# A change to a kernel

A Trainium2 kernel in raw Bass. Each change is traced through the code before it is run; then its result is given, and at the end why.

## The inputs

From the reference program:

~~~python
D_MODEL = 1024
BATCH = 1
SEQ = 256
DEPTH = 1
DEC_BATCH = 8
DEC_SEQ = 1
PAST_LEN = 256
PAGE_SIZE = 128
H_A = 4
DK_A = 128
DV_A = 128
W_A = H_A * DV_A
HGRN_CHUNK = 64
H_B = 4
DK_B = 64
DV_B = 2 * DK_B
QK_B = H_B * 2 * DK_B
W_B = H_B * DV_B
Q_BLOCK = 128
NEG_INF = -1e30
N_EXPERTS = 32
TOP_K = 4
D_FF = D_MODEL
SWIGLU_LIMIT = 7.0
SWIGLU_ALPHA = 1.702
MOE_BLOCK = 128
EPS = 1e-6
IN_SPLITS = (W_A, 2 * W_A, 3 * W_A, 4 * W_A, 4 * W_A + QK_B, 4 * W_A + 2 * QK_B,
             4 * W_A + 2 * QK_B + W_B, 4 * W_A + 2 * QK_B + W_B + D_MODEL)
D_IN = 4 * W_A + 2 * QK_B + W_B + 2 * D_MODEL
kernel_name = 'hgrn2_diffattn_moe_decoder_step'
~~~

The reference program's inputs, by name, type and shape:

~~~text
x_prompt: float32 [1, 256, 1024]
x_sample: float32 [8, 1, 1024]
cache_k: float32 [1, 20, 128, 4, 128]
cache_v: float32 [1, 20, 128, 4, 128]
state_hgrn: float32 [1, 8, 4, 128, 128]
page_table: int32 [8, 2]
c_prompt: float32 [1, 1024]
c_sample: float32 [8, 1024]
w_mod: float32 [1, 1024, 6144]
b_mod: float32 [1, 6144]
g_pre_mix: float32 [1, 1024]
g_post_mix: float32 [1, 1024]
g_pre_ffn: float32 [1, 1024]
g_post_ffn: float32 [1, 1024]
w_in: float32 [1, 1024, 5632]
hgrn_lb: float32 [2, 512]
g_hgrn: float32 [1, 4, 128]
lam_q1: float32 [1, 64]
lam_k1: float32 [1, 64]
lam_q2: float32 [1, 64]
lam_k2: float32 [1, 64]
g_subln: float32 [1, 128]
w_proj_a: float32 [1, 512, 1024]
w_proj_b: float32 [1, 512, 1024]
w_out: float32 [1, 1024, 1024]
w_router: float32 [1, 1024, 32]
b_router: float32 [1, 32]
w_gate_up: float32 [1, 32, 1024, 2048]
b_gate_up: float32 [1, 32, 2048]
w_down: float32 [1, 32, 1024, 1024]
b_down: float32 [1, 32, 1024]
~~~

## The kernel

This version passes the check below. Parts that the changes do not touch are left out, as marked.

~~~python
from contextlib import ExitStack
import numpy as np
import concourse.bass as bass
from concourse import mybir
F32 = mybir.dt.float32
BF16 = mybir.dt.bfloat16
I32 = mybir.dt.int32
U32 = mybir.dt.uint32
ALU = mybir.AluOpType
ACT = mybir.ActivationFunctionType
AX = mybir.AxisListType.X
P = 128
D = 1024
KC = D // P
TP = 256
NS = 8
T = TP + NS
NCH = 3
H = 4
DV = 128
W = H * DV
CHUNK = 64
NHC = TP // CHUNK
PAGE = 128
NPG = 2
PAST = NPG * PAGE
E = 32
TOPK = 4
M = 64
MAXB = E + T * TOPK // M
LIMIT = 7.0
ALPHA = 1.702
EPS = 1e-6
LAM_INIT = 0.2
NEG = -1e30
SLOT = 2048
D_IN = 5632
CONST_WIDTHS = [("ident", 128), ("ones", 128), ("tri", 128), ("iota_slot", M), ("iota_e", E),
                ("causal", 128), ("bias", H * 384), ("scan", T), ("sbias", PAST + 1), ("pair", 32),
                ("selp", 128), ("sels", NS), ("maps", 2), ("lamc", 2), ("onehot_e", E)]
CONST = {}
# ... lines 42 to 45 left out
NCONST = _at
def constants():
    c = np.zeros((P, NCONST), np.float32)
    def put(name, a):
        at, w = CONST[name]
        c[: a.shape[0], at:at + w] = a
# ... lines 52 to 55 left out
    put("iota_slot", np.tile(np.arange(M), (P, 1)))
    put("iota_e", np.tile(np.arange(E), (P, 1)))
    put("causal", ((p[:, None] // CHUNK == p[None, :] // CHUNK) & (p[:, None] <= p[None, :])))
    slopes = 2.0 ** (-8.0 * np.arange(1, H + 1) / H)
    bias = np.zeros((P, H, 384))
    for h in range(H):
        for lo, q0, n in ((0, 0, 128), (128, 128, 256)):
# ... lines 63 to 65 left out
    put("scan", np.tile((np.arange(T) % CHUNK != 0) & (np.arange(T) < TP), (P, 1)))
# ... lines 67 to 75 left out
IN_ORDER = [4, 5, 6, 0, 1, 2, 3, 7, 8, 9, 10]
IN_NAMES = {0: [f"aq{j}" for j in range(4)], 1: [f"af{j}" for j in range(4)], 2: ["va0", "va1", "vas"],
# ... lines 78 to 81 left out
UNITS = [("mod", 0, k) for k in range(KC)]
_mods = [("mod", g, k) for g in (1, 2) for k in range(KC)]
for _u in IN_ORDER:
    for _half in range(2):
        UNITS.append(("in", _u, _half))
        UNITS += _mods[:2]
        _mods = _mods[2:]
UNITS += [("pb", 0), ("pb", 1), ("pa", 0), ("pa", 1)] + [("wo", q) for q in range(4)]
UNIT_AT = {u: n for n, u in enumerate(UNITS)}
AUX_ORDER = ["vt", "mt0"] + [f"xt{k}" for k in range(KC)] + """
    qs tok0 tok1 toks qb0 qb1 qb2 qb3 vbs sc00 sc01 sc10 sc11 sc20 sc21 sc30 sc31
    pt0 pt1 qb4 pt2 qb5 pt3 qb6 ob0 qb7 ob1 ss ob2 ob3 kt0 kt1 pd as0 as1
    kv0 vas kv1 kks kv2 ou00 ou01 kv3 mt1 ou10 ou11 oa0 oa1 oa2 oa3 ou20 ou21 ou30 ou31 mt2
    nb0 nb1 nb2 na0 na1 na2 g1p0 g1p1 g1s0 g1s1""".split()
AUX_ORDER += ([f"h2t{k}" for k in range(KC)] + [f"h2r{c}{i}" for c in range(NCH) for i in range(2)]
              + ["rt0", "rt1", "rt2", "pos", "g2p0", "g2p1", "g2s0", "g2s1"])
AUX = {n: i for i, n in enumerate(AUX_ORDER)}
PROJ_ORDER = [n for u in IN_ORDER for n in IN_NAMES[u]]
PROJ = {n: i for i, n in enumerate(PROJ_ORDER)}
NPROJ = len(PROJ_ORDER)
def build(nc, a, o):
    ctx = ExitStack()
    with ctx:
        def sb(name, shape, dt=F32):
            return ctx.enter_context(nc.sbuf_tensor(name, shape, dt))
        sems = {}
        def S(name):
            if name not in sems:
                sems[name] = ctx.enter_context(nc.semaphore(name))
            return sems[name]
# ... lines 112 to 119 left out
        G = sb("G", [P, 2, D])
        va = sb("va", [P, 2, W])
        vas = sb("vas", [NS, W])
# ... lines 123 to 125 left out
        agT = sb("agT", [P, H, T])
# ... lines 127 to 139 left out
        ybuf = nc.dram_tensor("ybuf", (MAXB * M, D), F32, kind="Internal").ap()
        PB = [ctx.enter_context(nc.psum_tensor(f"PB{i}", [P, 512], F32)) for i in range(8)]
        def C(name, rows=P):
            at, w = CONST[name]
            return cst[0:rows, at:at + w]
        ident = C("ident")
        def late_tile(i, n=H * T):
            return late[:, i * H * T:i * H * T + n]
        AQ, FG, LN, GC, KK, KD, ET, OA, OB = (
            late_tile(i).rearrange("p (h t) -> p h t", h=H) for i in range(9))
        base = 9 * H * T
        SA = late[:, base:base + NHC * W].rearrange("p (c h v) -> p c h v", c=NHC, h=H)
        S0 = late[:, base + 2048:base + 4096].rearrange("p (s b v) -> p s b v", s=2, b=NS)
        QT = late[:, base + 4096:base + 4096 + H * T].rearrange("p (h t) -> p h t", h=H)
        at = base + 4096 + H * T
        KT_ = late[:, at:at + H * T].rearrange("p (h t) -> p h t", h=H)
        ET_rows = late_tile(6, 2 * W).rearrange("p (c n) -> p c n", c=2)
        A_rows = wide[:, 0:2 * W].rearrange("p (c h t) -> p c h t", c=2, h=H)
        def pr(h):
            return gates[:, h * 384:(h + 1) * 384]
# ... lines 160 to 163 left out
        eps = sb("eps", [P, 1])
        VTs = sb("VTs", [P, 72])
        AQf, FGf, LNf, GCf, KKf, KDf, ETf, OAf, OBf = (late_tile(i) for i in range(9))
# ... lines 167 to 171 left out
        vpg = G[:, :, :].rearrange("p s (g n) -> p s g n", g=NPG)
# ... lines 173 to 180 left out
        VT = sb("VT", [P, P])
        VC, VG1, VG2, VLB, VGA, VGB, NV = 0, 72, 80, 88, 96, 100, 101
# ... lines 183 to 203 left out
        assert at <= 640, at
        def sv(n, lo=0, hi=None, rows=P, r0=0):
            s, w = sm[n]
            return small[r0:rows, s + lo:s + (w if hi is None else hi)]
# ... lines 208 to 219 left out
        def slot(i):
            return ring[:, i * SLOT:(i + 1) * SLOT] if i < 4 else late[:, (i - 4) * SLOT:(i - 3) * SLOT]
        def aux(name):
            return PB[5 + AUX[name] % 3]
        rows_of = [P, P, NS]
        def after_unit(n):
            u = UNITS[n]
            if u[0] == "mod":
                return "mod_used", KC * u[1] + u[2] + 1
            if u[0] == "in":
                names = IN_NAMES[u[1]]
                if u[2] == 1:
                    return "proj_full", PROJ[names[-1]] + 1
                return ("proj_full", PROJ[names[1]] + 1) if len(names) == 4 else ("tok_half", 1 if u[1] == 6 else 2)
            if u[0] in ("pb", "pa"):
                return "merge_full", (KC if u[0] == "pa" else 0) + 4 * (u[1] + 1)
            return "yo_full", NCH
# ... lines 237 to 259 left out
            def load_expert(e, u):
                one = slice(e, e + 1) if isinstance(e, int) else bass.ds(e, 1)
                if u < 8:
                    src = a["w_gate_up"][0, one, u * P:(u + 1) * P, :]
                    src = src.rearrange("e p n -> p (e n)")
                    dst = slot(u)
                else:
                    src = a["w_down"][0, one, (u - 8) * 2 * P:(u - 7) * 2 * P, :]
                    src = src.rearrange("e (k p) n -> p (e k) n", p=P)
                    dst = slot(u).rearrange("p (k n) -> p k n", k=2)
                sp.dma_start(dst, src).then_inc(S(f"w{u}_landed"), 16)
# ... lines 271 to 286 left out
        def _(pool):
# ... lines 288 to 309 left out
            pool.wait_ge(S("pg_loaded"), 16)
            def pages(b, dst, cache, sem):
                for g in range(NPG):
                    page = pool.value_load(pgt[0:1, b * NPG + g:b * NPG + g + 1], min_val=0,
                                           max_val=a["cache_k"].shape[1] - 1)
                    src = a[cache][0, bass.ds(page, 1), :, :, :].rearrange("a p h n -> p (a h n)")
                    pool.dma_start(dst[:, b % 2, g, :], src).then_inc(S(f"{sem}{b % 2}_loaded"), 16)
            pool.wait_ge(S("hT_ready"), 1)
            for b in range(NS):
                if b >= 2:
                    pool.wait_ge(S("k_used"), b - 1)
                pages(b, kpg, "cache_k", "k")
            pages(0, vpg, "cache_v", "v")
            pages(1, vpg, "cache_v", "v")
            def next_values(lo):
                for b in (lo, lo + 1):
                    pool.wait_ge(S("v_used"), b - 1)
                    pages(b, vpg, "cache_v", "v")
            for h in range(H):
                pool.wait_ge(S("s0_ready"), h + 1)
                pool.dma_start(st_out[h], S0[:, h % 2, :, :]).then_inc(S(f"s0_{h % 2}_stored"), 16)
                if h == 0:
                    pool.wait_ge(S("state_ready"), 1)
                    pool.dma_start(o[4][0, 0].rearrange("h k v -> k h v"), SA[:, NHC - 1, :, :]).then_inc(S("st_stored"), 16)
                if h + 2 < H:
                    pool.wait_ge(S(f"s0_{h % 2}_stored"), 16)
                    pool.wait_ge(S("osa_used"), h + 1)
                    pool.dma_start(S0[:, h % 2, :, :], st_in[h + 2]).then_inc(S(f"s0_{h % 2}_loaded"), 16)
                if h >= 1:
                    next_values(2 * h)
            pool.wait_ge(S("tab_ready"), 1)
            pool.wait_ge(S("cst_loaded"), 16)
            at, _w = CONST["onehot_e"]
            pool.tensor_copy(sel[:, :], cst[0:96, at:at + 1].to_broadcast([96, M])).then_inc(S("sel_ready"), 1)
            with pool.Fori(1, E) as e:
                first = pool.value_load(tab[0:1, bass.ds(e, 1)], min_val=0, max_val=MAXB)
                pool.wait_ge(S("y_done"), first)
                pool.tensor_copy(sel[:, :], cst[0:96, bass.ds(e + at, 1)].to_broadcast([96, M])).then_inc(S("sel_ready"), 1)
            pool.wait_ge(S("y_all_stored"), 1)
# ... lines 349 to 358 left out
        def _(pe):
            def begin(name):
                if AUX[name] >= 3:
                    pe.wait_ge(S("aux_free"), AUX[name] - 2)
                return aux(name)
            def full(mm):
                mm.then_inc(S("aux_full"), 1)
            def unit(*key):
                n = UNIT_AT[key]
                pe.wait_ge(S(f"piece{n % 4}_landed"), 16 * (n // 4 + 1))
                return slot(n % 4)
            def tr(out, in_, n=P):
                return pe.transpose(out, in_, ident[0:n, 0:n])
            pe.wait_ge(S("small_loaded"), 16 * 8)
            full(tr(begin("vt")[:, 0:NV], vrows[0:NV, :], NV))
            def mod_part(g, k):
                if k == 0:
                    if g:
                        pe.wait_ge(S("mod_free"), g)
                    else:
                        pe.wait_ge(S("cT_ready"), 1)
                w = unit("mod", g, k)
                for j in range(4):
                    mm = pe.matmul(PB[4][32 * j:32 * j + 32, :], cT[:, k, :], w[:, j * 512:(j + 1) * 512],
                                   start=(k == 0), stop=(k == KC - 1))
                mm.then_inc(S("mod_used"), 1)
            mods = [(g, k) for g in (1, 2) for k in range(KC)]
            def two_mods():
                for _ in range(min(2, len(mods))):
                    mod_part(*mods.pop(0))
            def mod_cols(name, g):
                pe.wait_ge(S("mod_free"), g + 1)
                bank = begin(name)
                for q in range(4):
                    mm = tr(bank[:, q * P:(q + 1) * P], mod[:, g, q * P:(q + 1) * P])
                full(mm)
            def proj_bank(name):
                i = PROJ[name]
                if i >= 4:
                    pe.wait_ge(S("proj_free"), i - 3)
                return PB[i % 4]
            def in_T(u, *between):
                for j, name in enumerate(IN_NAMES[u]):
                    w = unit("in", u, j // 2)
                    bank = proj_bank(name)
                    for k in range(KC):
                        mm = pe.matmul(bank[:, 0:T], w[:, k * 256 + (j % 2) * P:k * 256 + (j % 2 + 1) * P], hT[:, k, :],
                                       start=(k == 0), stop=(k == KC - 1))
                    mm.then_inc(S("proj_full"), 1)
                    if j % 2:
                        two_mods()
                    if between:
                        for step in between[j]:
                            step[0](*step[1:])
            def in_tok(u, *between):
                names = IN_NAMES[u]
                banks = [proj_bank(n) for n in names]
                for half in range(2):
# ... lines 417 to 425 left out
                    for j in range(2):
                        for k in range(KC):
                            mm = pe.matmul(banks[2][:, (2 * half + j) * NS:(2 * half + j + 1) * NS],
                                           w[:, k * 256 + j * P:k * 256 + (j + 1) * P],
                                           hT[:, k, TP:T], start=(k == 0), stop=(k == KC - 1))
                    mm.then_inc(S("proj_full" if half else "tok_half"), 1)
                    two_mods()
                    for step in between[3 * half + 2]:
                        step[0](*step[1:])
            def feature_major(prefix, ready, first):
                for k in range(KC):
                    if k == 0:
                        pe.wait_ge(S(ready), 1)
                    bank = begin(f"{prefix}{k}")
                    for c in range(NCH):
                        n = rows_of[c]
                        mm = tr(bank[:, c * P:c * P + n], first[0:n, c, k * P:(k + 1) * P], n)
                    full(mm)
            def keys_to_rows(c):
                bank = begin(f"kt{c}")
                pe.wait_ge(S("hg_k2"), 1)
                for h in range(H):
                    mm = tr(bank[:, h * P:(h + 1) * P], LN[:, h, c * P:(c + 1) * P])
                full(mm)
            def chunk_scores(c):
                bank = begin(f"as{c}")
                pe.wait_ge(S("hg_qk"), 1)
                for h in range(H):
                    mm = pe.matmul(bank[:, h * P:(h + 1) * P], KD[:, h, c * P:(c + 1) * P],
                                   AQ[:, h, c * P:(c + 1) * P], start=True, stop=True)
                full(mm)
            def chunk_update(c):
                bank = begin(f"kv{c}")
                pe.wait_ge(S("k2_rows"), 2)
                pe.wait_ge(S("proj_free"), PROJ["va1"] + 1)
                r = (c % 2) * CHUNK
                for h in range(H):
                    mm = pe.matmul(bank[:, h * P:(h + 1) * P],
                                   ET_rows[r:r + CHUNK, c // 2, h * P:(h + 1) * P],
                                   va[r:r + CHUNK, c // 2, h * P:(h + 1) * P], start=True, stop=True)
                full(mm)
            def out_a(h):
                bank = begin(f"oa{h}")
                pe.wait_ge(S("state_ready"), 1)
                for c in range(2):
                    mm = pe.matmul(bank[:, c * P:(c + 1) * P], va[:, c, h * P:(h + 1) * P],
                                   A_rows[:, c, h, :], start=True, stop=False)
                    for i in range(2):
                        g = 2 * c + i
                        if g:
                            mm = pe.matmul(bank[:, g * CHUNK:(g + 1) * CHUNK], SA[:, g - 1, h, :],
                                           AQ[:, h, g * CHUNK:(g + 1) * CHUNK], start=False, stop=(i == 1))
                full(mm)
            def rows_from(name, src, cols, n):
                bank = begin(name)
                pe.wait_ge(S("proj_free"), PROJ["bq3" if src is QT else "bk3"] + 1)
                if name == "kks":
                    pe.wait_ge(S("kk_ready"), 1)
                for h in range(H):
                    mm = tr(bank[0:n, h * P:(h + 1) * P], src[:, h, cols])
                full(mm)
            def value_rows(name, src):
                bank = begin(name)
                pe.wait_ge(S("proj_free"), PROJ[name] + 1)
                for h in range(H):
                    mm = tr(bank[0:NS, h * P:(h + 1) * P], sv(src, h * NS, (h + 1) * NS))
                full(mm)
            def outer(h):
                for b in range(2):
                    bank = begin(f"ou{h}{b}")
                    pe.wait_ge(S("aux_free"), AUX["kks"] + 1)
                    pe.wait_ge(S("vm_ready"), h + 1)
                    full(pe.matmul(bank[:, :], tok[0:NS, h * P:(h + 1) * P], vm[:, 4 * b:4 * b + 4, :],
                                   start=True, stop=True))
            def out_sample(h):
                pe.wait_ge(S("mod_free"), 3)
                pe.wait_ge(S("s0_ready"), h + 1)
                for b in range(NS):
                    mm = pe.matmul(PB[4][:, h * NS + b:h * NS + b + 1], S0[:, h % 2, b, :],
                                   AQ[:, h, TP + b:TP + b + 1], start=True, stop=True)
                mm.then_inc(S("osa_used"), 1)
            def scores(h, m):
                bank = begin(f"sc{h}{m}")
                pe.wait_ge(S("proj_free"), PROJ["bk3"] + 1)
                q, kk = QT[64 * m:64 * m + 64, h, :], KT_[64 * m:64 * m + 64, h, :]
                pe.matmul(bank[:, 0:P], q[:, 0:P], kk[:, 0:P], start=True, stop=True)
                full(pe.matmul(bank[:, P:3 * P], q[:, P:2 * P], kk[:, 0:2 * P], start=True, stop=True))
            def probs_T(h):
                bank = begin(f"pt{h}")
                pe.wait_ge(S("pd_ready"), h + 1)
                for i in range(3):
                    mm = tr(bank[:, i * P:(i + 1) * P], pr(h)[:, i * P:(i + 1) * P])
                full(mm)
            def out_b(h):
                bank = begin(f"ob{h}")
                pe.wait_ge(S("aux_free"), AUX[f"pt{h}"] + 1)
                pe.wait_ge(S("proj_free"), PROJ["vb1"] + 1)
                v = vb[:, :, h * P:(h + 1) * P]
                pe.matmul(bank[:, 0:P], v[:, 0, :], pr(h)[:, 0:P], start=True, stop=True)
                pe.matmul(bank[:, P:2 * P], v[:, 0, :], pr(h)[:, P:2 * P], start=True, stop=False)
                full(pe.matmul(bank[:, P:2 * P], v[:, 1, :], pr(h)[:, 2 * P:3 * P], start=False, stop=True))
            def query_rows(b):
                bank = begin(f"qb{b}")
                pe.wait_ge(S("aux_free"), AUX["qs"] + 1)
                full(pe.matmul(bank[:, :], ident[0:NS, b:b + 1].to_broadcast([NS, P]), qs_rows[0:NS, :],
                               start=True, stop=True))
            def sample_scores():
                bank = begin("ss")
                pe.wait_ge(S("cst_loaded"), 16)
                pe.wait_ge(S("self_ready"), 1)
                pe.wait_ge(S("k_used"), NS)
                for g in range(NPG):
                    tr(bank[0:64, g * P:(g + 1) * P], sS[:, g, :])
                full(pe.matmul(bank[0:64, PAST:PAST + 1], self_lhs, C("ones")[:, 0:1], start=True, stop=True))
            def sample_probs():
                bank = begin("pd")
                pe.wait_ge(S("pair_ready"), 1)
                for g in range(NPG):
                    pe.matmul(bank[:, g * 32:(g + 1) * 32], sP[:, g * P:(g + 1) * P], sC, start=True, stop=True)
                full(pe.matmul(bank[:, 64:96], sPb, sC, start=True, stop=True))
            def sample_values(b):
                pe.wait_ge(S("mod_free"), 3)
                pe.wait_ge(S("aux_free"), AUX["pd"] + 1)
                pe.wait_ge(S(f"v{b % 2}_loaded"), 32 * (b // 2 + 1))
                for h in range(H):
                    for g in range(NPG):
                        mm = pe.matmul(PB[4][:, 64 + h * NS + b:65 + h * NS + b], vpg[:, b % 2, g, h * P:(h + 1) * P],
                                       sD[:, g * 32 + b * H + h:g * 32 + b * H + h + 1],
                                       start=(g == 0), stop=(g == NPG - 1))
                mm.then_inc(S("v_used"), 1)
            for k in range(KC):
                mod_part(0, k)
            mod_cols("mt0", 0)
            feature_major("xt", "xn_ready", xn)
            pe.wait_ge(S("hT_ready"), 1)
            in_T(4)
            in_T(5)
            in_tok(6, [(rows_from, "qs", QT, slice(TP, T), NS)],
                   [(rows_from, "tok0", KT_, slice(0, P), P)],
                   [(rows_from, "tok1", KT_, slice(P, 2 * P), P)],
                   [(rows_from, "toks", KT_, slice(TP, T), NS), (query_rows, 0)],
                   [(query_rows, 1)], [(query_rows, 2)])
            in_T(0, [(query_rows, 3), (value_rows, "vbs", "vbT")], [(scores, 0, 0)], [(scores, 0, 1)], [(scores, 1, 0)])
            in_T(1, [(scores, 1, 1)], [(scores, 2, 0)], [(scores, 2, 1)], [(scores, 3, 0)])
            in_tok(2, [(scores, 3, 1)], [(probs_T, 0)], [(probs_T, 1)], [(query_rows, 4)], [(probs_T, 2)],
                   [(query_rows, 5)])
            in_T(3, [(probs_T, 3), (query_rows, 6)], [(out_b, 0), (query_rows, 7)], [(out_b, 1), (sample_scores,)],
                 [(out_b, 2), (out_b, 3)])
            in_T(7, [(keys_to_rows, 0), (keys_to_rows, 1)], [(sample_probs,)], [(chunk_scores, 0)], [(chunk_scores, 1)])
            in_T(8, [(chunk_update, 0), (value_rows, "vas", "vaT")],
                 [(chunk_update, 1), (rows_from, "kks", KK, slice(TP, T), NS)],
                 [(chunk_update, 2), (outer, 0)], [(chunk_update, 3), (mod_cols, "mt1", 1)])
            in_T(9, [(out_sample, 0), (outer, 1)], [(out_a, 0), (out_a, 1)],
                 [(out_sample, 1), (out_a, 2), (out_a, 3), (sample_values, 0), (sample_values, 1)],
                 [(outer, 2), (sample_values, 2), (sample_values, 3)])
            in_T(10, [(out_sample, 2), (outer, 3)], [(sample_values, 4), (sample_values, 5)],
                 [(out_sample, 3), (sample_values, 6), (sample_values, 7)], [(mod_cols, "mt2", 2)])
            for xname, sq, ready in (("b", KDf, "sqb_ready"), ("a", ETf, "sqa_ready")):
                pe.wait_ge(S(ready), 1)
                for i in range(3):
                    full(pe.matmul(begin(f"n{xname}{i}")[:, 0:352], C("ones"), sq[:, i * 352:(i + 1) * 352],
                                   start=True, stop=True))
            def branch(name, src, first):
                for s in range(KC):
                    w = unit(name, s // 4)
                    i = first + s
                    if i >= 4:
                        pe.wait_ge(S("merge_free"), i - 3)
                    for h in range(H):
                        mm = pe.matmul(PB[i % 4][:, 0:T], w[:, h * 512 + (s % 4) * P:h * 512 + (s % 4 + 1) * P],
                                       src[:, h, :], start=(h == 0), stop=(h == H - 1))
                    mm.then_inc(S("merge_full"), 1)
            pe.wait_ge(S("proj_free"), NPROJ)
            pe.wait_ge(S("oF_ready"), 1)
            branch("pb", OB, 0)
            def spread(kind, tile, j0):
                for who, sl, n in (("p", C("selp"), P), ("s", C("sels"), NS)):
                    for i in range(2):
                        j = j0 + i
                        mm = pe.matmul(begin(f"{kind}{who}{i}")[0:n, :], sl[32 * j:32 * j + 32, :],
                                       tile[32 * j:32 * j + 32, :], start=True, stop=True, tile_position=(32 * j, 0))
                        full(mm)
            pe.wait_ge(S("grow_ready"), 2)
            spread("g1", mod[:, 1, :], 0)
            pe.wait_ge(S("oF_ready"), 2)
            branch("pa", OA, KC)
            pe.wait_ge(S("merge_free"), 2 * KC)
# ... lines 613 to 650 left out
            def gather():
                for k in range(KC):
                    for c in range(NCH):
                        mm = pe.matmul(PB[3][:, k * M:(k + 1) * M], xn[:, c, k * P:(k + 1) * P],
                                       mo["Pm"][:, c * M:(c + 1) * M], start=(c == 0), stop=(c == NCH - 1))
                mm.then_inc(S("gathered"), 1)
# ... lines 657 to 701 left out
        def _(act):
            chain = {}
            def do(ins, sem="act_link"):
                chain[sem] = chain.get(sem, 0) + 1
                ins.then_inc(S(sem), 1)
                act.wait_ge(S(sem), chain[sem])
# ... lines 708 to 730 left out
            def bank(name):
                i = PROJ[name]
                act.wait_ge(S("proj_full"), i + 1)
                return PB[i % 4]
            def take(dst, name, j, func=ACT.Copy, **kw):
                do(act.activation(dst[:, j, :], bank(f"{name}{j % 8}")[:, 0:T], func, **kw), "proj_free")
            def prompt_exp(h, m):
                i = 2 * h + m
                act.wait_ge(S("s_ready"), i + 1)
                for q, (lo, hi) in enumerate(((0, P), (P, 3 * P))):
                    c = 2 * i + q
                    s = att[h % 2][:, m, lo:hi]
                    do(act.activation(s, s, ACT.Exp, bias=sv("nm", c, c + 1), accum_out=sv("l", c, c + 1)), "p_ready")
            def take_rows(name, dst, sample):
                for c in range(2):
                    do(act.activation(dst[:, c, :], bank(f"{name}{c}")[:, :], ACT.Copy), "proj_free")
                do(act.activation(sample, bank(f"{name}s")[:, 0:32], ACT.Copy), "proj_free")
# ... lines 748 to 782 left out
            act.wait_ge(S("gd_ready"), 1)
            do(act.activation(LN[:, :, 0:TP], LN[:, :, 0:TP], ACT.Exp))
            do(act.activation(sv("egl").rearrange("p (h c) -> p h c", h=H),
                              GC[:, :, CHUNK - 1:TP:CHUNK], ACT.Exp), "egl_ready")
            for j in range(H):
                take(agT, "ag", j)
            act.wait_ge(S("ss_ready"), 1)
            do(act.activation(sP, sP, ACT.Exp, bias=sv("snm", rows=64), accum_out=sv("sl", rows=64)), "sp_ready")
            do(act.activation(OAf, agT[:, :, :].rearrange("p h t -> p (h t)"), ACT.Sigmoid), "gsig_ready")
            act.wait_ge(S("aux_free"), AUX["ob3"] + 1)
            for j in range(KC):
                take(gaT, "ga", j, ACT.Sigmoid)
            for j in range(KC):
                take(gbT, "gb", j, ACT.Sigmoid)
            act.wait_ge(S("ob_ready"), 1)
            do(act.activation(KDf, OBf, ACT.Square), "sqb_ready")
            act.wait_ge(S("oa_ready"), 1)
            do(act.activation(ETf, OAf, ACT.Square), "sqa_ready")
            for i, ms in enumerate((GCf, LNf)):
                act.wait_ge(S("ms_ready"), i + 1)
                do(act.activation(ms, ms, ACT.Sqrt, bias=eps[:, :]), "hrms_ready")
            for c in range(NCH):
                n = rows_of[c]
                act.wait_ge(S("yo_full"), c + 1)
                for i in range(2):
                    do(act.activation(eqt[0:n, 0:512], PB[2 * (c % 2) + i][0:n, :], ACT.Square,
                                      accum_out=sv("y2", 2 * c + i, 2 * c + i + 1, n)), "y2_ready")
                act.wait_ge(S("y2_summed"), c + 1)
                do(act.activation(sv("rs", c, c + 1, n), sv("rs", c, c + 1, n), ACT.Sqrt, scale=1.0 / D,
                                  bias=eps[0:n, :]), "yrms_ready")
            for c in range(NCH):
                n = rows_of[c]
# ... lines 815 to 823 left out
            act.wait_ge(S("gathered"), 1)
            act.activation(mo["xT"], PB[3][:, :], ACT.Copy).then_inc(S("xT_ready"), 1)
            act.wait_ge(S("tab_ready"), 1)
            nblocks = act.value_load(tab[0:1, E:E + 1], min_val=1, max_val=MAXB)
            with act.Fori(0, nblocks) as b:
                act.wait_ge(S("glu_ready"), b + 1)
                act.activation(mo["sig"], mo["glu"], ACT.Sigmoid, scale=ALPHA).then_inc(S("sig_ready"), 1)
                act.wait_ge(S("gathered"), b + 2)
                act.activation(mo["xT"], PB[3][:, :], ACT.Copy).then_inc(S("xT_ready"), 1)
                act.wait_ge(S("actT_done"), b + 1)
                act.activation(mo["actT"], PB[4][:, :], ACT.Copy).then_inc(S("actT_ready"), 1)
                act.wait_ge(S("y_done"), b + 1)
                act.wait_ge(S("y_stored"), b * 32)
                act.activation(mo["y"], PB[2][:, :], ACT.Copy).then_inc(S("y_free"), 1)
                act.wait_ge(S("y_free"), b + 1)
                for half in range(2):
# ... lines 840 to 863 left out
        def _(dve):
            chain = {}
            def do(ins, sem="dve_link"):
                chain[sem] = chain.get(sem, 0) + 1
                ins.then_inc(S(sem), 1)
                dve.wait_ge(S(sem), chain[sem])
            def bank(name):
                dve.wait_ge(S("aux_full"), AUX[name] + 1)
                return aux(name)
            def ts(out, in_, s1, s2, op0, op1=None, sem="dve_link"):
                do(dve.tensor_scalar(out, in_, s1, s2, op0, op1) if op1 is not None
                   else dve.tensor_scalar(out, in_, s1, None, op0), sem)
            def tt(out, x0, x1, op, sem="dve_link"):
                do(dve.tensor_tensor(out, x0, x1, op), sem)
            def stt(out, x0, s, x1, op0, op1, sem="dve_link"):
                do(dve.scalar_tensor_tensor(out, x0, s, x1, op0, op1), sem)
            def copy(out, in_, sem="dve_link"):
                do(dve.tensor_copy(out, in_), sem)
            do(dve.memset(small[:, :], 0.0))
# ... lines 883 to 903 left out
            def mod_rows(g):
                dve.wait_ge(S("mod_used"), KC * (g + 1))
                if g == 0:
                    dve.wait_ge(S("bmod_loaded"), 64)
                do(dve.tensor_tensor(mod[:, g, :], PB[4][:, :], mod[:, g, :], ALU.add), "mod_free")
            def scale_cols(A, b4, kind, gains):
                src = b4.rearrange("p (q j r) -> p j q r", q=4, j=4)[:, 2 * kind:2 * kind + 2, :, 0:9]
                for j in range(2):
                    g = VT[:, gains + 4 * j:gains + 4 * j + 4].unsqueeze(2).to_broadcast([P, 4, 9])
                    stt(A[:, 4 * j:4 * j + 4, :], src[:, j], 1.0, g, ALU.add, ALU.mult)
            def shift_cols(SH, b4, kind):
                src = b4.rearrange("p (q j r) -> p j q r", q=4, j=4)[:, 2 * kind:2 * kind + 2, :, 0:9]
                for j in range(2):
                    copy(SH[:, 4 * j:4 * j + 4, :], src[:, j])
            def free():
                dve.nop().then_inc(S("aux_free"), 1)
            def modulate(prefix, A, SH):
                for k in range(KC):
                    b = bank(f"{prefix}{k}")
                    ts(hT[:, k, 0:TP], b[:, 0:TP], A[:, k, 0:1], SH[:, k, 0:1], ALU.mult, ALU.add)
                    tt(hT[:, k, TP:T], b[:, TP:T], A[:, k, 1:9], ALU.mult)
                    free()
                tt(hT[:, :, TP:T], hT[:, :, TP:T], SH[:, :, 1:9], ALU.add)
                dve.nop().then_inc(S("hT_ready"), 1)
# ... lines 928 to 951 left out
            mod_rows(1)
            def rows_out(name, dst, ready=None):
                copy(dst, bank(name)[0:dst.shape[0], :])
                free()
                if ready:
                    dve.nop().then_inc(S(ready), 1)
            def query(b):
                q = bank(f"qb{b}")
                dve.wait_ge(S(f"k{b % 2}_loaded"), 32 * (b // 2 + 1))
                tt(prod, kpg[:, b % 2, :, :], q[:, :].unsqueeze(1).to_broadcast([P, NPG, W]), ALU.mult)
                free()
                do(dve.tensor_reduce(sS[:, :, 8 * b:8 * b + 8], prod.rearrange("p g (r d) -> p g r d", d=64),
                                     AX, ALU.add))
                dve.nop().then_inc(S("k_used"), 1)
            def biased(h, m):
                i = 2 * h + m
                b = bank(f"sc{h}{m}")
                at, _w = CONST["bias"]
                s = att[h % 2]
                tt(s[:, m, :], b[:, 0:384], cst[:, at + h * 384:at + (h + 1) * 384], ALU.add)
                free()
                for q, (lo, hi) in enumerate(((0, P), (P, 3 * P))):
                    do(dve.tensor_reduce(sv("nm", 2 * i + q, 2 * i + q + 1), s[:, m, lo:hi], AX, ALU.max, negate=True))
                dve.nop().then_inc(S("s_ready"), 1)
            def difference(h):
                s = att[h % 2]
                dve.wait_ge(S("p_ready"), 4 * h + 4)
                do(dve.reciprocal(sv("r", 4 * h, 4 * h + 4), sv("l", 4 * h, 4 * h + 4)))
                ts(sv("r", 4 * h + 2, 4 * h + 4), sv("r", 4 * h + 2, 4 * h + 4), sv("lam", 4, 5), None, ALU.mult)
                for q, (lo, hi) in enumerate(((0, P), (P, 3 * P))):
                    r0, r1 = sv("r", 4 * h + q, 4 * h + q + 1), sv("r", 4 * h + 2 + q, 4 * h + 3 + q)
                    ts(s[:, 0, lo:hi], s[:, 0, lo:hi], r0, None, ALU.mult)
                    stt(pr(h)[:, lo:hi], s[:, 1, lo:hi], r1, s[:, 0, lo:hi], ALU.mult, ALU.add)
                dve.nop().then_inc(S("pd_ready"), 1)
            def probs(h):
                copy(pr(h), bank(f"pt{h}")[:, 0:384])
                free()
            def out_b(h):
                copy(OB[:, h, 0:TP], bank(f"ob{h}")[:, 0:TP])
                free()
            def out_a(h):
                copy(OA[:, h, 0:TP], bank(f"oa{h}")[:, 0:TP])
                free()
# ... lines 995 to 1080 left out
            def chunk_state(c):
                b = bank(f"kv{c}")
                for h in range(H):
                    kv = b[:, h * P:(h + 1) * P]
                    if c == 0:
                        copy(SA[:, 0, h, :], kv)
                    else:
                        i = h * NHC + c
                        stt(SA[:, c, h, :], SA[:, c - 1, h, :], sv("egl", i, i + 1), kv, ALU.mult, ALU.add)
                free()
            def diagonal(h):
                tt(vm, vas[:, h * P:(h + 1) * P].unsqueeze(1).to_broadcast([NS, NS, P]),
                   ident[0:NS, 0:NS].unsqueeze(2).to_broadcast([NS, NS, P]), ALU.mult, "vm_ready")
            def sample_state(h):
                dve.wait_ge(S(f"s0_{h % 2}_loaded"), 16 * (h // 2 + 1))
                for b2 in range(2):
                    b = bank(f"ou{h}{b2}")
                    for i in range(4):
                        s = 4 * b2 + i
                        stt(S0[:, h % 2, s, :], S0[:, h % 2, s, :], FG[:, h, TP + s:TP + s + 1],
                            b[:, i * P:(i + 1) * P], ALU.mult, ALU.add)
                    free()
                dve.nop().then_inc(S("s0_ready"), 1)
            chunk_state(0)
            copy(vas[:, :], bank("vas")[0:NS, :])
            free()
            diagonal(0)
            chunk_state(1)
            dve.wait_ge(S("zero_stored"), 16)
            copy(tok[0:NS, :], bank("kks")[0:NS, :])
            free()
            chunk_state(2)
            sample_state(0)
            chunk_state(3)
            dve.nop().then_inc(S("state_ready"), 1)
            diagonal(1)
            shift_cols(SH2, bank("mt1"), 1)
            free()
            sample_state(1)
            diagonal(2)
            for h in range(H):
                out_a(h)
            sample_state(2)
            diagonal(3)
            sample_state(3)
            tt(OB[:, :, TP:T], sv("vbT").rearrange("p (h b) -> p h b", h=H),
               sD[:, 64:96].rearrange("p (b h) -> p h b", h=H), ALU.mult)
            dve.wait_ge(S("v_used"), NS)
            tt(OB[:, :, TP:T], OB[:, :, TP:T], PB[4][:, 64:64 + H * NS].rearrange("p (h b) -> p h b", h=H), ALU.add)
            dve.nop().then_inc(S("ob_ready"), 1)
            dve.wait_ge(S("osa_used"), H)
            copy(OA[:, :, TP:T], PB[4][:, 0:H * NS].rearrange("p (h b) -> p h b", h=H))
            dve.nop().then_inc(S("oa_ready"), 1)
            scale_cols(A2, bank("mt2"), 0, VG2)
            free()
            dve.wait_ge(S("gpost_loaded"), 64)
            tt(mod[0:64, 1, :], mod[0:64, 1, :], gpost[0:64, :], ALU.mult, "grow_ready")
            tt(mod[64:128, 2, :], mod[64:128, 2, :], gpost[64:128, :], ALU.mult, "grow_ready")
            ts(sv("gsl"), VT[:, VGB:VGB + 1], 1.0 - LAM_INIT, None, ALU.mult)
            for xname, OT, ms, msf in (("b", OB, GC, GCf), ("a", OA, LN, LNf)):
                for i in range(3):
                    cols = slice(i * 352, (i + 1) * 352)
                    ts(msf[:, cols], bank(f"n{xname}{i}")[:, 0:352], 1.0 / DV, None, ALU.mult)
                    free()
                dve.nop().then_inc(S("ms_ready"), 1)
                dve.wait_ge(S("hrms_ready"), 1 if xname == "b" else 2)
                do(dve.reciprocal(msf, msf))
                for h in range(H):
                    g = VT[:, VGA + h:VGA + h + 1] if xname == "a" else sv("gsl")
                    stt(OT[:, h, :], OT[:, h, :], g, ms[:, h, :], ALU.mult, ALU.mult)
                if xname == "a":
                    tt(OT[:, :, :], OT[:, :, :], agT[:, :, :], ALU.mult)
                dve.nop().then_inc(S("oF_ready"), 1)
            for s in range(KC):
                dve.wait_ge(S("merge_full"), s + 1)
                tt(gbT[:, s, :], gbT[:, s, :], PB[s % 4][:, 0:T], ALU.mult, "merge_free")
            def spread_rows(kind):
                for who, i, n in (("p", 0, P), ("s", 1, NS)):
                    for half in range(2):
                        copy(G[0:n, i, half * 512:(half + 1) * 512], bank(f"{kind}{who}{half}")[0:n, :])
                        free()
            spread_rows("g1")
            for s in range(KC):
# ... lines 1164 to 1244 left out
            with dve.Fori(0, nblocks) as b:
                dve.tensor_scalar(sv("grel"), sv("grel"), float(-M), None, ALU.add).then_inc(S("grel_moved"), 1)
                dve.wait_ge(S("grel_moved"), b + 1)
                dve.tensor_tensor(eq3, iota, g3, ALU.is_equal).then_inc(S("eq_ready"), 1)
# ... lines 1249 to 1252 left out
                dve.wait_ge(S("P_ready"), b + 2)
                dve.tensor_scalar(mo["glu"], PB[0][:, :], LIMIT, None, ALU.min).then_inc(S("glu_ready"), 1)
                dve.tensor_scalar(mo["lin"], PB[1][:, :], LIMIT, -LIMIT, ALU.min, ALU.max).then_inc(S("gu_free"), 1)
                dve.wait_ge(S("glu_ready"), b + 1)
                dve.wait_ge(S("gu_free"), b + 1)
# ... lines 1258 to 1278 left out
_INS = ["x_prompt", "x_sample", "cache_k", "cache_v", "state_hgrn", "page_table", "c_prompt", "c_sample",
# ... lines 1280 to 1282 left out
_OUTS = [(1, TP, D), (NS, 1, D), (1, 1, TP, H, DV), (1, 1, TP, H, DV), (1, 1, H, P, DV),
         (1, NS, 1, H, DV), (1, NS, 1, H, DV), (1, NS, H, P, DV)]
def kernel(**inputs):
# ... lines 1286 to 1291 left out
    for name, v in given.items():
        arrays[f"in_{name}"] = v
        aps[name] = nc.dram_tensor(f"in_{name}", v.shape, mybir.dt.from_np(v.dtype), kind="ExternalInput").ap()
    outs = [nc.dram_tensor(f"out_{i}", s, F32, kind="ExternalOutput").ap() for i, s in enumerate(_OUTS)]
# ... lines 1296 to 1299 left out
~~~

## The check

Each version is built for the chip and then run in the instruction-level simulator with its race detector on. The run must end, and the outputs must be finite and agree with the reference within bounds. A version can fail by a data race, a semaphore race, a deadlock, NaN or inf, wrong values, a read of memory that it has not written, or a refusal by the build. The simulator fills memory that was never written with NaN and refuses most reads of bytes that still belong to an earlier tile.

## Change 1, to the kernel above

~~~diff
--- before.py
+++ after.py
@@ -91,8 +91,8 @@
 AUX_ORDER = ["vt", "mt0"] + [f"xt{k}" for k in range(KC)] + """
     qs tok0 tok1 toks qb0 qb1 qb2 qb3 vbs sc00 sc01 sc10 sc11 sc20 sc21 sc30 sc31
     pt0 pt1 qb4 pt2 qb5 pt3 qb6 ob0 qb7 ob1 ss ob2 ob3 kt0 kt1 pd as0 as1
-    kv0 vas kv1 kks kv2 ou00 ou01 kv3 mt1 ou10 ou11 oa0 oa1 oa2 oa3 ou20 ou21 ou30 ou31 mt2
-    nb0 nb1 nb2 na0 na1 na2 g1p0 g1p1 g1s0 g1s1""".split()
+    kv0 vas kv1 kks kv2 ou00 ou01 kv3 mt1 ou10 ou11 oa0 oa1 oa2 oa3 ou20 ou21 nb0 nb1 nb2 ou30 ou31 mt2
+    na0 na1 na2 g1p0 g1p1 g1s0 g1s1""".split()
 AUX_ORDER += ([f"h2t{k}" for k in range(KC)] + [f"h2r{c}{i}" for c in range(NCH) for i in range(2)]
               + ["rt0", "rt1", "rt2", "pos", "g2p0", "g2p1", "g2s0", "g2s1"])
 AUX = {n: i for i, n in enumerate(AUX_ORDER)}
@@ -321,10 +321,9 @@
                 pages(b, kpg, "cache_k", "k")
             pages(0, vpg, "cache_v", "v")
             pages(1, vpg, "cache_v", "v")
-            def next_values(lo):
-                for b in (lo, lo + 1):
-                    pool.wait_ge(S("v_used"), b - 1)
-                    pages(b, vpg, "cache_v", "v")
+            for b in range(2, NS):
+                pool.wait_ge(S("v_used"), b - 1)
+                pages(b, vpg, "cache_v", "v")
             for h in range(H):
                 pool.wait_ge(S("s0_ready"), h + 1)
                 pool.dma_start(st_out[h], S0[:, h % 2, :, :]).then_inc(S(f"s0_{h % 2}_stored"), 16)
@@ -335,8 +334,6 @@
                     pool.wait_ge(S(f"s0_{h % 2}_stored"), 16)
                     pool.wait_ge(S("osa_used"), h + 1)
                     pool.dma_start(S0[:, h % 2, :, :], st_in[h + 2]).then_inc(S(f"s0_{h % 2}_loaded"), 16)
-                if h >= 1:
-                    next_values(2 * h)
             pool.wait_ge(S("tab_ready"), 1)
             pool.wait_ge(S("cst_loaded"), 16)
             at, _w = CONST["onehot_e"]
@@ -553,6 +550,11 @@
                                        sD[:, g * 32 + b * H + h:g * 32 + b * H + h + 1],
                                        start=(g == 0), stop=(g == NPG - 1))
                 mm.then_inc(S("v_used"), 1)
+            def head_sums(branch, sq):
+                for i in range(3):
+                    bank = begin(f"n{branch}{i}")
+                    pe.wait_ge(S(f"sq{branch}_ready"), 1)
+                    full(pe.matmul(bank[:, 0:352], C("ones"), sq[:, i * 352:(i + 1) * 352], start=True, stop=True))
             for k in range(KC):
                 mod_part(0, k)
             mod_cols("mt0", 0)
@@ -571,20 +573,15 @@
                    [(query_rows, 5)])
             in_T(3, [(probs_T, 3), (query_rows, 6)], [(out_b, 0), (query_rows, 7)], [(out_b, 1), (sample_scores,)],
                  [(out_b, 2), (out_b, 3)])
-            in_T(7, [(keys_to_rows, 0), (keys_to_rows, 1)], [(sample_probs,)], [(chunk_scores, 0)], [(chunk_scores, 1)])
-            in_T(8, [(chunk_update, 0), (value_rows, "vas", "vaT")],
+            in_T(7, [(keys_to_rows, 0), (keys_to_rows, 1)], [(sample_probs,)],
+                 [(chunk_scores, 0), (sample_values, 0), (sample_values, 1)], [(chunk_scores, 1)])
+            in_T(8, [(chunk_update, 0), (value_rows, "vas", "vaT"), (sample_values, 2), (sample_values, 3)],
                  [(chunk_update, 1), (rows_from, "kks", KK, slice(TP, T), NS)],
-                 [(chunk_update, 2), (outer, 0)], [(chunk_update, 3), (mod_cols, "mt1", 1)])
-            in_T(9, [(out_sample, 0), (outer, 1)], [(out_a, 0), (out_a, 1)],
-                 [(out_sample, 1), (out_a, 2), (out_a, 3), (sample_values, 0), (sample_values, 1)],
-                 [(outer, 2), (sample_values, 2), (sample_values, 3)])
-            in_T(10, [(out_sample, 2), (outer, 3)], [(sample_values, 4), (sample_values, 5)],
-                 [(out_sample, 3), (sample_values, 6), (sample_values, 7)], [(mod_cols, "mt2", 2)])
-            for xname, sq, ready in (("b", KDf, "sqb_ready"), ("a", ETf, "sqa_ready")):
-                pe.wait_ge(S(ready), 1)
-                for i in range(3):
-                    full(pe.matmul(begin(f"n{xname}{i}")[:, 0:352], C("ones"), sq[:, i * 352:(i + 1) * 352],
-                                   start=True, stop=True))
+                 [(chunk_update, 2), (outer, 0), (sample_values, 4), (sample_values, 5)], [(chunk_update, 3), (mod_cols, "mt1", 1)])
+            in_T(9, [(out_sample, 0), (outer, 1), (sample_values, 6), (sample_values, 7)], [(out_a, 0), (out_a, 1)],
+                 [(out_sample, 1), (out_a, 2), (out_a, 3)], [(outer, 2), (head_sums, "b", KDf)])
+            in_T(10, [(out_sample, 2), (outer, 3)], [(mod_cols, "mt2", 2)], [(out_sample, 3)], [])
+            head_sums("a", ETf)
             def branch(name, src, first):
                 for s in range(KC):
                     w = unit(name, s // 4)
@@ -793,14 +790,17 @@
             for j in range(KC):
                 take(gaT, "ga", j, ACT.Sigmoid)
             for j in range(KC):
+                if j == 3:
+                    act.wait_ge(S("ob_ready"), 1)
+                    do(act.activation(KDf, OBf, ACT.Square), "sqb_ready")
+                if j == 5:
+                    act.wait_ge(S("ms_ready"), 1)
+                    do(act.activation(GCf, GCf, ACT.Sqrt, bias=eps[:, :]), "hrms_ready")
                 take(gbT, "gb", j, ACT.Sigmoid)
-            act.wait_ge(S("ob_ready"), 1)
-            do(act.activation(KDf, OBf, ACT.Square), "sqb_ready")
             act.wait_ge(S("oa_ready"), 1)
             do(act.activation(ETf, OAf, ACT.Square), "sqa_ready")
-            for i, ms in enumerate((GCf, LNf)):
-                act.wait_ge(S("ms_ready"), i + 1)
-                do(act.activation(ms, ms, ACT.Sqrt, bias=eps[:, :]), "hrms_ready")
+            act.wait_ge(S("ms_ready"), 2)
+            do(act.activation(LNf, LNf, ACT.Sqrt, bias=eps[:, :]), "hrms_ready")
             for c in range(NCH):
                 n = rows_of[c]
                 act.wait_ge(S("yo_full"), c + 1)
@@ -1101,6 +1101,20 @@
                             b[:, i * P:(i + 1) * P], ALU.mult, ALU.add)
                     free()
                 dve.nop().then_inc(S("s0_ready"), 1)
+            def head_norm(branch, OT, ms, msf):
+                for i in range(3):
+                    cols = slice(i * 352, (i + 1) * 352)
+                    ts(msf[:, cols], bank(f"n{branch}{i}")[:, 0:352], 1.0 / DV, None, ALU.mult)
+                    free()
+                dve.nop().then_inc(S("ms_ready"), 1)
+                dve.wait_ge(S("hrms_ready"), 1 if branch == "b" else 2)
+                do(dve.reciprocal(msf, msf))
+                for h in range(H):
+                    g = VT[:, VGA + h:VGA + h + 1] if branch == "a" else sv("gsl")
+                    stt(OT[:, h, :], OT[:, h, :], g, ms[:, h, :], ALU.mult, ALU.mult)
+                if branch == "a":
+                    tt(OT[:, :, :], OT[:, :, :], agT[:, :, :], ALU.mult)
+                dve.nop().then_inc(S("oF_ready"), 1)
             chunk_state(0)
             copy(vas[:, :], bank("vas")[0:NS, :])
             free()
@@ -1118,39 +1132,29 @@
             free()
             sample_state(1)
             diagonal(2)
-            for h in range(H):
-                out_a(h)
-            sample_state(2)
-            diagonal(3)
-            sample_state(3)
+            out_a(0)
+            out_a(1)
             tt(OB[:, :, TP:T], sv("vbT").rearrange("p (h b) -> p h b", h=H),
                sD[:, 64:96].rearrange("p (b h) -> p h b", h=H), ALU.mult)
             dve.wait_ge(S("v_used"), NS)
             tt(OB[:, :, TP:T], OB[:, :, TP:T], PB[4][:, 64:64 + H * NS].rearrange("p (h b) -> p h b", h=H), ALU.add)
             dve.nop().then_inc(S("ob_ready"), 1)
-            dve.wait_ge(S("osa_used"), H)
-            copy(OA[:, :, TP:T], PB[4][:, 0:H * NS].rearrange("p (h b) -> p h b", h=H))
-            dve.nop().then_inc(S("oa_ready"), 1)
+            out_a(2)
+            out_a(3)
+            ts(sv("gsl"), VT[:, VGB:VGB + 1], 1.0 - LAM_INIT, None, ALU.mult)
+            sample_state(2)
+            diagonal(3)
+            head_norm("b", OB, GC, GCf)
+            sample_state(3)
             scale_cols(A2, bank("mt2"), 0, VG2)
             free()
             dve.wait_ge(S("gpost_loaded"), 64)
             tt(mod[0:64, 1, :], mod[0:64, 1, :], gpost[0:64, :], ALU.mult, "grow_ready")
             tt(mod[64:128, 2, :], mod[64:128, 2, :], gpost[64:128, :], ALU.mult, "grow_ready")
-            ts(sv("gsl"), VT[:, VGB:VGB + 1], 1.0 - LAM_INIT, None, ALU.mult)
-            for xname, OT, ms, msf in (("b", OB, GC, GCf), ("a", OA, LN, LNf)):
-                for i in range(3):
-                    cols = slice(i * 352, (i + 1) * 352)
-                    ts(msf[:, cols], bank(f"n{xname}{i}")[:, 0:352], 1.0 / DV, None, ALU.mult)
-                    free()
-                dve.nop().then_inc(S("ms_ready"), 1)
-                dve.wait_ge(S("hrms_ready"), 1 if xname == "b" else 2)
-                do(dve.reciprocal(msf, msf))
-                for h in range(H):
-                    g = VT[:, VGA + h:VGA + h + 1] if xname == "a" else sv("gsl")
-                    stt(OT[:, h, :], OT[:, h, :], g, ms[:, h, :], ALU.mult, ALU.mult)
-                if xname == "a":
-                    tt(OT[:, :, :], OT[:, :, :], agT[:, :, :], ALU.mult)
-                dve.nop().then_inc(S("oF_ready"), 1)
+            dve.wait_ge(S("osa_used"), H)
+            copy(OA[:, :, TP:T], PB[4][:, 0:H * NS].rearrange("p (h b) -> p h b", h=H))
+            dve.nop().then_inc(S("oa_ready"), 1)
+            head_norm("a", OA, LN, LNf)
             for s in range(KC):
                 dve.wait_ge(S("merge_full"), s + 1)
                 tt(gbT[:, s, :], gbT[:, s, :], PB[s % 4][:, 0:T], ALU.mult, "merge_free")
~~~

### Trace

1. The diff, hunk by hunk.
 - Hunk 1: `AUX_ORDER` puts nb0..nb2 before ou30, ou31, mt2; bank rotation `PB[5 + AUX % 3]`, `aux_full`, `aux_free`.
 - Hunks 2-3: Pool loads V pages 2..7 (`vpg`, `v_used`, `v0/v1_loaded`) before the state loop; `next_values` goes.
 - Hunk 4: new PE `head_sums`, `begin` then a wait on `sq{branch}_ready`; reads KDf/ETf.
 - Hunk 5: `sample_values` 0..7 move into `in_T(7)`, `in_T(8)`, `in_T(9)` j=0 (PB[4] columns 64..95); `head_sums("b")` into `in_T(9)` j=3; mt2 into `in_T(10)` j=1.
 - Hunk 6: ACT Square of OBf into KDf before `gb` j=3, Sqrt of GCf before `gb` j=5; `proj_free`, `ob_ready`, `ms_ready`, `hrms_ready`.
 - Hunks 7-8: DVE `head_norm`; the read of PB[4] columns 64..95 moves up after `out_a(1)`; the copy of columns 0..31 moves last.

2. Aux order. Indices: kv0=43, vas 44, kv1 45, kks 46, kv2 47, ou00 48, ou01 49, kv3 50, mt1 51, ou10 52, ou11 53, oa0..3 54..57, ou20 58, ou21 59, nb0..2 60..62, ou30 63, ou31 64, mt2 65, na 66..68. PE fills: oa0..3, `outer 2`, `head_sums b`, `outer 3`, mt2, `head_sums a`. DVE frees: `out_a` 0..3, `sample_state(2)`, `head_norm b`, `sample_state(3)`, mt2, `head_norm a`. Both sequences equal the list, so the counters stay in step.

3. Which projection banks do the moved ACT lines gate? `IN_ORDER` gives four names each for 4, 5, 0, 1, 3 and three for 6, 2: aq0=11, ag0=22, then 26..41 for units 7..10. The ACT loop takes `ga` 0..7 then `gb` 0..7, so units 7, 8 are ga0..7 (26..33), unit 9 is gb0..3 (34..37), unit 10 is gb4..7 (38..41). The rest of `IN_NAMES` is left out. `proj_bank(i)` needs `proj_free >= i-3`, the take of index i-4.

4. Deadlock through the Square before gb3? ACT waits `ob_ready`; DVE gives it after `out_a(1)` (aux_full 56, PE unit 9 j=1) and `v_used >= 8` (unit 9 j=0). PE's unit 9 j=0..3 needs takes of ga4..ga7 only. At j=3, `outer 2` needs aux_free 56 and 57 (`out_a(1)`, `out_a(2)`) and `vm_ready` 3 (`diagonal(2)`, earlier). nb0 needs aux_free 58 (`out_a(3)`), then `sqb_ready`: ACT has taken gb2 (proj_full 37, unit 9 j=2) and `ob_ready` is up. nb1, nb2 need aux_free 59, 60 from `sample_state(2)`, which needs `s0_0_loaded` 32; Pool issues that after `osa_used >= 1` from `out_sample(0)`. The chain resolves.

5. The Sqrt before gb5. It waits `ms_ready >= 1`, from `head_norm b` after nb2. ACT first takes gb4 (index 38): PE issues gb4 after `head_sums b`, needing take gb0. DVE then waits `hrms_ready >= 1`. PE meanwhile: `out_sample(2)` needs `s0_ready` 3 (given), `outer 3` needs aux_free 61, 62 (nb frees, before `ms_ready`), gb5 needs take gb1, mt2 needs aux_free 63 (nb2). gb6 needs take gb2; `out_sample(3)` needs `s0_ready` 4, after `head_norm b`, which needs ACT's gb4 and Sqrt. No cycle appears.

6. Pool. V page b waits `v_used >= b-1`; b=2 needs 1, b=7 needs 6. Values 0,1 run in unit 7 j=2, values 4,5 in unit 8 j=2 after `outer 0`. None of these need the state loop, since `sample_state(0)` uses the first load (`s0_0_loaded` 16). PE waits `v{b%2}_loaded >= 32*(b//2+1)`, and a slot is refilled only after its reader completes: b=6 waits `v_used >= 5`, value 4. `out_sample(0)` precedes values 6,7 on PE, and Pool reaches `osa_used` after issuing page 7; consistent.

7. `mod_free >= 3` in `sample_values(0)`, now at unit 7 j=2. The 16 mods run two per half-unit: group 1 during units 4, 5, group 2 during units 6, 0. PE finishes writing PB[4] long before. The place of DVE's `mod_rows(2)` is left out; mt1 in unit 8 does not constrain it.

8. KDf and GCf overwritten earlier? KD is read by `chunk_scores` (unit 7), and Square follows `ob_ready`, which follows DVE's reads of oa banks filled after those matmuls. GC was read by ACT's Exp into `egl`, which `chunk_state` uses before `head_norm b`. Square reads all of OB; prompt columns were copied by DVE `out_b` earlier. `gsl` is written before `head_norm b`. These close.

9. PB[4]: does the moved DVE read meet a PE write? The read is `tt(OB[:, :, TP:T], OB[:, :, TP:T], PB[4][:, 64:64 + H * NS]...)` after `v_used >= NS`. PE order after value 7: gb1, `out_a` 0,1, gb2, then `out_sample(1)` writing `PB[4][:, 8:16]` on all 128 partitions. Its waits: `mod_free 3`, `s0_ready >= 2` (DVE `sample_state(1)`, before the read), and for gb2 `proj_free >= 33` (ACT take of ga6). `begin("oa1")` needs aux_free 53, ou10's free, also before the read. The first PE wait on a DVE action after the read is `begin("ou20")`, aux_free 56 is `out_a(1)`, still before the read; `begin("oa2")` needs 54. Only aux_free 57 (`out_a(2)`, for ou21) follows it, and that comes after `out_sample(1)`.

10. The other direction. DVE before the read waits `aux_full >= 56` (oa1) and `v_used >= 8`; both are raised before `out_sample(1)` in PE order. `osa_used >= 2` is not awaited. So the DVE read of columns 64..95 and the eight matmuls into columns 8..15 of PB[4] have no order. The Trainium skill, PSUM — Partial Sum Buffer, states that two engines on one bank and quadrant collide even at disjoint columns, and that guards go by bank. In the version before the change `v_used >= NS` came from value 7, issued after `out_sample(3)`, and matmuls complete in program order, so every PE write to PB[4] was finished. The change removes that cover for `out_sample(1)`. `out_sample(2)` and (3) wait `s0_ready` 3 and 4, after the read, and are ordered.

11. Accumulation bits: each value group (g=0 start, g=1 stop) is contiguous on PE, so no `start=True` of `out_sample` falls inside one. The final copy of columns 0..31 waits `osa_used >= 4`, after all PB[4] writes.

12. Weighing. Counters, slots and cycles close in steps 2-8 and 11, with `mod_rows(2)` unseen. The one fault found is step 10: a DVE read of PB[4] unordered against `out_sample(1)` matmuls into the same bank, present on every schedule as a missing edge. The columns are disjoint, so values could still come out right if only bytes are compared, but a bank conflict counts as a race. The forecast is a PSUM bank conflict on PB[4].

Verdict before the run: it fails with a data race (chance of passing: 27 in 100).

### Result

The version failed with a data race.

~~~text
PsumBankConflict: PSUM bank conflict (core 0): DVE READ(PB4) and the earlier PE WRITE(PB4) both use PSUM bank 4, partitions 0-31, and nothing orders them: the earlier instruction is PE instruction #708 and engine DVE is only synchronized with PE instructions through #697.
Prior Instruction I-1813 :  PE Matmult out=[dt.float32@PB4_set+10:[[512, 128], [1, 1]]] in=[dt.float32@late_set+522:[[16384, 128], [1, 1]], dt.float32@late_set+12832:[[16384, 128], [1, 128]]] start_tensor_calc=True stop_tensor_calc=True tile_size=(128, 128) tile_position=(0, 0) 
Current Instruction I-3393 : DVE TensorTensor wait:S[v_used]>=8 out=[dt.float32@late_set+8704:[[16384, 128], [264, 4], [1, 8]]] in=[dt.float32@late_set+8704:[[16384, 128], [264, 4], [1, 8]], dt.float32@PB4_set+64:[[512, 128], [1, 32]]] op=AluOpType.add  update:S[dve_link]++1
~~~

## Trying a fix

Step 10 found it: `DVE READ(PB4)` is the `tt` after `v_used >= 8`, synchronized through PE #697. PE #708 writes `PB4_set+10`, column 10, so it is `out_sample(1)` with `b = 2`. The read needs `osa_used >= 2`, raised by the last matmul of `out_sample(1)`; `out_sample(2)` already waits for `s0_ready` 3.

~~~diff
--- before.py
+++ after.py
@@ -1138,4 +1138,5 @@
                sD[:, 64:96].rearrange("p (b h) -> p h b", h=H), ALU.mult)
             dve.wait_ge(S("v_used"), NS)
+            dve.wait_ge(S("osa_used"), 2)
             tt(OB[:, :, TP:T], OB[:, :, TP:T], PB[4][:, 64:64 + H * NS].rearrange("p (h b) -> p h b", h=H), ALU.add)
             dve.nop().then_inc(S("ob_ready"), 1)
~~~

The new wait puts all eight `out_sample(1)` matmuls before the read, and `s0_ready` 3 keeps `out_sample(2)` after it. No cycle should arise: `out_sample(1)` needs `s0_ready` 2, already given, and its place in PE order needs only ACT's take of `ga6`, before the `ob_ready` wait. Later increments of `osa_used` follow this wait. The remaining risk is a second fault behind the first, in the moved norm work or left-out lines; none shows in the printed code. Chance of passing: 88 in 100.

The patched version passed the check.

The run confirms that `osa_used >= 2` closes the race and brings no deadlock in the simulator; the patched version was not run on a chip. It cures the fault, giving up the add's overlap with `out_sample(1)`. The forecast's "needs only ACT's take of `ga6`" is false: `begin("oa1")` also waits for `aux_free >= 55`, raised before the add. Placing `out_sample(1)` between `outer(1)` and `sample_values(6)` is another place, untested.

## Why change 1 failed

The rule comes from the Trainium skill, PSUM — Partial Sum Buffer: two engines must not use one bank and quadrant at once, even at disjoint columns. In the original kernel `sample_values` 7 followed `out_sample(3)`, and matmuls complete in program order, so `v_used >= NS` covered every such write.

On a chip an overlap raises `PSUM_COLLISION` (status 1004), and the colliding read can return wrong data.

The trace in hindsight. Steps 9 and 10 decided it, naming the pair in the message. Step 2 is false: "kv0=43" is 45 (as0 is 43), so every index listed is two low: oa0..3 are 56..59, nb0..2 62..64, mt2 67. The error carries on: "aux_full 56" in steps 4 and 10 is 58; step 4's aux_free 56 to 60 are 58 to 62; step 5's "61, 62" and "63" are 63, 64 and 65; step 9's 53, 54, 56, 57 are 55, 56, 58, 59. The named frees stay right. Step 9 also misnames `begin("ou20")` as the first PE wait on a DVE action after the read; that wait is `begin("ou21")`, as its next sentence has it. Steps 3 and 7 rested on left-out lines (`IN_NAMES`, `mod_rows(2)`); the patched version keeps both placements and passes, so neither hides a simulator deadlock.

To carry over. When one engine's access to a PSUM bank is moved in a raw Bass kernel, list every access by another engine to the same bank and quadrants, whatever its columns, and find for each what orders it before or after the moved one. A counter that covered matmuls only through PE program order loses that cover when its producer moves up past them.
